# A change to a kernel

A Trainium2 kernel in Tile for eight cores. Each change is traced through the code before it is run; then its result is given, and at the end why.

## The inputs

From the reference program:

~~~python
D_MODEL = 1024
BATCH = 1
SEQ = 512
DEPTH = 1
GRID_W = 64
HEAD_DIM = 64
NA_HEADS = 8
NA_WIN_H = 8
NA_WIN_W = 16
GQA_HEADS = 8
GQA_KV_HEADS = 2
Q_BLOCK = 128
ROPE_THETA = 10000.0
PEER_HEADS = 8
PEER_NKEYS = 128
PEER_EXPERTS = PEER_NKEYS * PEER_NKEYS
PEER_QDIM = 256
PEER_HALF = PEER_QDIM // 2
PEER_TOPK = 16
PEER_CHUNK = 128
EPS = 1e-6
NA_WIDTH = NA_HEADS * HEAD_DIM
GQA_Q_WIDTH = GQA_HEADS * HEAD_DIM
GQA_KV_WIDTH = GQA_KV_HEADS * HEAD_DIM
IN_SPLITS = (NA_WIDTH, NA_WIDTH, NA_WIDTH, GQA_Q_WIDTH, GQA_KV_WIDTH, GQA_KV_WIDTH, D_MODEL, D_MODEL)
IN_WIDTH = sum(IN_SPLITS)
IN_SPLIT_POINTS = tuple(int(p) for p in np.cumsum(IN_SPLITS)[:-1])
kernel_name = "hybrid_natten_gqa_peer_encoder"
_drawn_inputs = setup_float32
def setup_float32(seed: int = 0) -> dict:
    key = jax.random.key(0)
    ks = jax.random.split(key, 16)
    f32 = jnp.float32
    nrm = lambda k, shape, scale: jax.random.normal(k, shape, f32) * scale
    return {
        "x": nrm(ks[0], (BATCH, SEQ, D_MODEL), 1.0),
        "norm1_g": 1.0 + nrm(ks[1], (DEPTH, D_MODEL), 0.1),
        "w_in": nrm(ks[2], (DEPTH, D_MODEL, IN_WIDTH), D_MODEL ** -0.5),
        "na_rpb": nrm(ks[3], (DEPTH, NA_HEADS, 2 * NA_WIN_H - 1, 2 * NA_WIN_W - 1), 0.5),
        "gqa_q_norm_g": 1.0 + nrm(ks[4], (DEPTH, HEAD_DIM), 0.1),
        "gqa_k_norm_g": 1.0 + nrm(ks[5], (DEPTH, HEAD_DIM), 0.1),
        "w_proj_a": nrm(ks[6], (DEPTH, NA_WIDTH, D_MODEL), NA_WIDTH ** -0.5),
        "w_proj_b": nrm(ks[7], (DEPTH, GQA_Q_WIDTH, D_MODEL), GQA_Q_WIDTH ** -0.5),
        "w_out": nrm(ks[8], (DEPTH, D_MODEL, D_MODEL), D_MODEL ** -0.5),
        "norm2_g": 1.0 + nrm(ks[9], (DEPTH, D_MODEL), 0.1),
        "peer_w_q": nrm(ks[10], (DEPTH, D_MODEL, PEER_HEADS * PEER_QDIM), D_MODEL ** -0.5),
        "peer_sub_keys": nrm(ks[11], (DEPTH, PEER_HEADS, 2, PEER_NKEYS, PEER_HALF), PEER_HALF ** -0.5),
        "peer_u": nrm(ks[12], (DEPTH, PEER_EXPERTS, D_MODEL), D_MODEL ** -0.5),
        "peer_v": nrm(ks[13], (DEPTH, PEER_EXPERTS, D_MODEL), PEER_HEADS ** -0.5),
        "norm_f_g": 1.0 + nrm(ks[14], (D_MODEL,), 0.1),
    }
def setup_float32(seed=0):
    import zlib
    import numpy as np
    out = dict(_drawn_inputs(seed))
    spreads = {}
    factors = {'gqa_q_norm_g': 4.656, 'gqa_k_norm_g': 4.395}
    for name, (base, spread) in spreads.items():
        noise = np.random.default_rng([zlib.crc32(name.encode()), seed]).standard_normal(out[name].shape)
        drawn = base * np.exp(spread * noise) if base else spread * noise
        out[name] = jnp.asarray(drawn.astype(out[name].dtype))
    for name, factor in factors.items():
        out[name] = (out[name] * factor).astype(out[name].dtype)
    return out
def setup_inputs():
    return {k: jnp.asarray(v).astype(jnp.bfloat16) for k, v in setup_float32(0).items()}
~~~

## The kernel

This version passes the check below. Parts that the changes do not touch are left out, as marked.

~~~python
import numpy as np
import ml_dtypes
from concourse import mybir
import concourse.bass as bass
from concourse.kernels.custom_comms.mesh import tile_mesh_alltoall_device, tile_mesh_allgather_device
BF = mybir.dt.bfloat16
F32 = mybir.dt.float32
U32 = mybir.dt.uint32
I32 = mybir.dt.int32
SYNC = mybir.DependencyInfo(mybir.DependencyClass.Sync, mybir.DependencyReason.DATA)
ALL = [list(range(8))]
A8 = ("core_a", "core_b", "hbm")
ACT = mybir.ActivationFunctionType
OP = mybir.AluOpType
AX = mybir.AxisListType
NEG = -1e30
EPS = 1e-6
def input_shard_spec():
    return {
        "na_rpb": (None, A8, None, None),
        "peer_w_q": (None, None, A8),
        "peer_sub_keys": (None, A8, None, None, None),
    }
def _tables():
    bf = ml_dtypes.bfloat16
    inv = 10000.0 ** (-np.arange(16, dtype=np.float32) / 16)
    t = np.arange(512)
    ang = np.stack([(t // 64)[:, None] * inv, (t % 64)[:, None] * inv], 1).astype(np.float32)
    cos, sin = np.cos(ang), np.sin(ang)
    c = np.stack([cos, cos], 2).reshape(512, 64)
    s = np.stack([-sin, sin], 2).reshape(512, 64)
    rope = np.stack([c, s], 1).reshape(4, 128, 2, 64).transpose(1, 2, 0, 3)
    q = np.arange(64)
    st = np.clip(q - 8, 0, 48)
    win = (q[None, :] >= st[:, None]) & (q[None, :] < st[:, None] + 16)
    msk = np.where(win, 0.0, NEG).astype(np.float32)
    msk = np.concatenate([msk[::-1], msk[::-1]], 0)
    xch = np.kron(np.eye(2, dtype=np.float32), np.eye(64, dtype=np.float32)[::-1])
    iota = np.broadcast_to(np.arange(128, dtype=np.float32), (128, 128))
    cb = np.concatenate([np.eye(128, dtype=np.float32), np.ones((128, 128), np.float32), iota, msk, xch, np.tile(np.eye(16, dtype=np.float32), (8, 1)), np.tile(np.eye(4, dtype=np.float32), (32, 1))], 1)
    return np.ascontiguousarray(rope, dtype=np.float32), cb.astype(bf)
def kernel(tc, ins, outs):
    nc = tc.nc
    V, S, T, P = nc.vector, nc.scalar, nc.tensor, nc.gpsimd
    rope_np, cb_np = _tables()
    rope_d = nc.inline_tensor(rope_np, name="ropetab")
    cb_d = nc.inline_tensor(cb_np, name="cbtab")
    pid = nc.sync.partition_id()
    kvo = (pid // 4) * 64
    with (
        tc.sbuf_pool(name="sb", bufs=1) as sb,
        tc.psum_pool(name="ps", bufs=1) as ps,
        tc.tile_pool(name="dr", bufs=1, space=bass.MemoryType.DRAM) as dr,
        tc.manual_schedule(),
    ):
        esz = {BF: 2, F32: 4, U32: 4, I32: 4}
        MX = {}
        cur = {"k": 0, "a": 0, "w": 0, "q": 0, "u": 0}
        K0 = 16384
        base = {"k": 0, "t": K0, "u": K0 + 32768, "q": K0 + 65536, "w": K0 + 98304, "a": K0 + 131072}
        def mk(name, shape, dt, reg, at=None):
            n = int(np.prod(shape[1:])) * esz[dt]
            n = (n + 31) // 32 * 32
            if at is None:
                at = cur[reg]
                cur[reg] += n
            MX[reg] = max(MX.get(reg, (0, '')), (at + n, name))
            return sb.tile(shape, dt, name=name, tag=name, offset=base[reg] + at)
        def mt(name):
            return ps.tile([128, 1024], BF, name=name, tag="mm", bufs=6)
        def tp(name):
            return ps.tile([128, 1024], BF, name=name, tag="tp", bufs=2)
        def mm(name):
            return ps.tile([128, 512], F32, name=name, tag="mm", bufs=6)
        def bcast(ap, shape):
            return ap.to_broadcast(shape)
        cb = mk("cb", [128, 596], BF, "k")
        ident, ones, iota, wmask, xchg = cb[:, 0:128], cb[:, 128:256], cb[:, 256:384], cb[:, 384:448], cb[:, 448:576]
        seld = (cb[:, 576:592], cb[:, 592:596])
        gro = mk("gro", [24, 128], BF, "k")
        gcol = mk("gcol", [128, 24], F32, "k")
        g1f, g2f, gff = gcol[:, 0:8], gcol[:, 8:16], gcol[:, 16:24]
        iou = mk("iou", [128, 128], U32, "k")
        code = mk("code", [128, 80], U32, "k")
        keys = mk("keys", [128, 2, 128], BF, "k")
        KT = mk("KT", [128, 2, 128], BF, "k")
        x1T = mk("x1T", [128, 8, 64], F32, "k")
        xownT = mk("xownT", [128, 8, 64], BF, "k")
        xown = mk("xown", [64, 1024], BF, "k")
        x = mk("x", [128, 4, 1024], BF, "a")
        xT = mk("xT", [128, 8, 512], BF, "a")
        wr = mk("wr", [128, 8, 640], BF, "a")
        whi = mk("whi", [128, 8, 128], BF, "a")
        xgT = mk("xgT", [128, 8, 512], BF, "a")
        wlo = mk("wlo", [128, 8, 128], BF, "a")
        ropet = mk("ropet", [128, 2, 4, 64], F32, "a")
        gqk = mk("gqk", [128, 2, 64], BF, "a")
        ropeC = mk("ropeC", [128, 4, 2, 64], F32, "a")
        ropeS = mk("ropeS", [128, 4, 2, 64], F32, "a")
        T2 = mk("T2", [128, 14, 64], BF, "a")
        zrow = mk("zrow", [128, 128], BF, "a")
        wab = mk("wab", [128, 8, 1024], BF, "w")
        wout = mk("wout", [128, 8, 1024], BF, "w")
        un = [mk(f"un{i}", [128, 4, 1024], BF, "u") for i in range(4)]
        uT = sb.tile([128, 8, 2048], BF, name="uT", tag="uT", offset=base["t"])
        wq = mk("wq", [128, 8, 256], BF, "q")
        epst = mk("epst", [128, 1], F32, "k")
        zd = dr.tile([15, 128], BF, name="zd")
        xin = ins["x"][0].rearrange("(a p) d -> p a d", p=128)
        w_in = ins["w_in"][0].rearrange("(n p) c -> p n c", p=128)
        def expert_rows(name, i):
            return ins[name][0, bass.ds(pid * 2048 + i * 512, 512), :].rearrange("(i p) d -> p i d", p=128)
        D = nc.sync.dma_start
        def wload(lo, n, off):
            D(out=wr[:, :, lo:lo + n], in_=w_in[:, :, bass.ds(off, n)])
        gains = [ins["norm1_g"][0], ins["norm2_g"][0], ins["norm_f_g"]]
        def gload(j):
            D(out=gro[j * 8:j * 8 + 8, :], in_=gains[j].rearrange("(n p) -> n p", p=128))
        D(out=x[:, 0, :], in_=xin[:, 0, :])
        D(out=cb[:], in_=cb_d[:, :])
        D(out=x[:, 1, :], in_=xin[:, 1, :])
        for j in range(3):
            gload(j)
        for a in range(2, 4):
            D(out=x[:, a, :], in_=xin[:, a, :])
        wload(128, 64, pid * 64 + 1536)
        wload(192, 64, kvo + 2048)
        D(out=ropet[:], in_=rope_d[:, :, :, :])
        for j, g in enumerate(("gqa_q_norm_g", "gqa_k_norm_g")):
            D(out=gqk[:, j, :], in_=ins[g][0:1, :].to_broadcast([128, 64]))
        P.memset(zrow[0:15, :], NEG)
        D(out=zrow[0:15, 48:79], in_=ins["na_rpb"][0, 0])
        wload(0, 64, pid * 64)
        wload(64, 64, pid * 64 + 512)
        D(out=zd[:, :], in_=zrow[0:15, :])
        wload(256, 64, kvo + 2176)
        wload(320, 64, pid * 64 + 1024)
        for rr in range(2):
            z0 = zd[1 - rr:15 - rr, :]
            D(out=T2[64 * rr:64 * rr + 64, :, :], in_=bass.AP(z0.tensor, z0.offset, [[1, 64], [128, 14], [1, 64]]))
        wload(384, 256, pid * 256 + 2304)
        wo_in = ins["w_out"][0].rearrange("(n p) d -> p n d", p=128)
        D(out=wab[0:64], in_=ins["w_proj_a"][0].rearrange("(r p) d -> p r d", p=64))
        D(out=wab[64:128], in_=ins["w_proj_b"][0].rearrange("(r p) d -> p r d", p=64))
        D(out=xown[:], in_=ins["x"][0, bass.ds(pid * 64, 64), :])
        D(out=keys[:], in_=ins["peer_sub_keys"][0, 0].rearrange("p n c -> n p c"))
        for j in range(2):
            D(out=wout[:, :, j * 512:(j + 1) * 512], in_=wo_in[:, :, j * 512:(j + 1) * 512])
        D(out=wq[:], in_=ins["peer_w_q"][0].rearrange("(n p) c -> p n c", p=128))
        LNEXP = "natural_log_exp_and_others"
        def rsqrt(out, in_, scale=1.0):
            S.activation(out, in_, ACT.Ln, bias=epst[:], scale=scale)
            S.activation(out, out, ACT.Exp, scale=-0.5)
        junk = mk("junk", [128, 512], BF, "k")
        V.memset(junk[:], 0.0)
        jn = [0]
        def warm(n):
            jn[0] += 1
            z = mm(f"warm{jn[0]}")
            for _ in range(n):
                T.matmul(z[:], lhsT=junk[:, 0:128], rhs=junk[:], start=True, stop=True)
        P.memset(epst[:], EPS)
        S.preload_act_table_set(LNEXP)
        P.iota(iou[:], [[1, 128]], base=0, channel_multiplier=0)
        P.iota(code[:, 0:64], [[16, 8], [1, 8]], base=0, channel_multiplier=0)
        P.iota(code[:, 64:72], [[1, 8]], base=8, channel_multiplier=0)
        P.iota(code[:, 72:80], [[16, 8]], base=128, channel_multiplier=0)
        ssq = mk("ssq", [128, 4], F32, "k")
        sqj = mk("sqj", [128, 1024], BF, "t", at=0)
        rstd = mk("rstd", [128, 4], F32, "k")
        vv = mk("vv", [128, 8], F32, "k")
        vt_ = mk("vt_", [128, 8], F32, "k")
        Rb = mk("Rb", [128, 512], F32, "a")
        warm(6)
        def x_t(a, t):
            for n in range(8):
                T.transpose(t[:, n * 128:(n + 1) * 128], x[:, a, n * 128:(n + 1) * 128], ident)
            V.tensor_copy(xT[:, :, a * 128:(a + 1) * 128], t[:].rearrange("p (n t) -> p n t", n=8))
        def ssum(a):
            S.activation(sqj[:], x[:, a, :], ACT.Square, accum_out=ssq[:, a:a + 1])
        def w_split(n):
            if n % 3 == 2:
                P.tensor_scalar(whi[:, n, :], wr[:, n, 128:256], g1f[:, n:n + 1], None, OP.mult)
            else:
                S.activation(whi[:, n, :], wr[:, n, 128:256], ACT.Copy, scale=g1f[:, n:n + 1])
            V.scalar_tensor_tensor(wlo[:, n, :], wr[:, n, 128:256], g1f[:, n:n + 1], whi[:, n, :], OP.mult, OP.subtract)
        def xgs(n):
            V.tensor_scalar(xgT[:, n, :], xT[:, n, :], g1f[:, n:n + 1], None, OP.mult)
        x_t(0, tp("xt0"))
        x_t(1, tp("xt1"))
        gtp = mt("gtp")
        T.transpose(gtp[:, 0:24], gro[:], ident[0:24, 0:24])
        V.tensor_copy(gcol[:], gtp[:, 0:24])
        x_t(2, mt("xt2"))
        x_t(3, mt("xt3"))
        for a in range(4):
            ssum(a)
        warm(4)
        for n in range(8):
            w_split(n)
        CS = [128, 4, 64]
        for j in range(2):
            P.tensor_tensor(ropeC[:, :, j, :], ropet[:, 0], gqk[:, j, :].unsqueeze(1).to_broadcast(CS), OP.mult)
        for h in range(2):
            for j in range(2):
                P.tensor_tensor(
                    ropeS[:, :, j, :].rearrange("p a (s h i) -> p a s h i", s=2, h=2)[:, :, :, h, :],
                    ropet[:, 1].rearrange("p a (s h i) -> p a s h i", s=2, h=2)[:, :, :, h, :],
                    gqk[:, j, :].rearrange("p (s h i) -> p s h i", s=2, h=2)[:, :, 1 - h, :].unsqueeze(1).to_broadcast([128, 4, 2, 16]), OP.mult)
        T2f = T2[:].rearrange("p x w -> p (x w)")
        Vt = mk("Vt", [128, 4, 128], BF, "a")
        qk32 = mk("qk32", [128, 4, 2, 64], F32, "a")
        sq32 = mk("sq32", [128, 8, 64], F32, "a", at=0)
        kn = mk("kn", [128, 4, 64], F32, "a", at=2048)
        t1 = mk("t1", [128, 4, 2, 64], F32, "a", at=4096)
        t2 = mk("t2", [128, 4, 2, 64], F32, "a", at=6144)
        ms = mk("ms", [128, 4, 2], F32, "k")
        xn = mk("xn", [128, 8, 512], BF, "t", at=2048)
        rq = mk("rq", [128, 4], F32, "k")
        r2 = mk("r2", [128, 4], F32, "k")
        qkaT = mk("qkaT", [128, 2, 512], BF, "a")
        qaT, kaT = qkaT[64:128, 0, :], qkaT[64:128, 1, :]
        sendY = mk("sendY", [128, 8, 64], BF, "a")
        sendG = mk("sendG", [128, 8, 128], BF, "a")
        X1 = mk("X1", [128, 4, 2, 64], BF, "a")
        X2 = mk("X2", [128, 4, 2, 64], BF, "a")
        X3 = mk("X3", [128, 4, 64], BF, "a")
        nat = [mm(f"nat{a}") for a in range(4)]
        def nat_mm(a, n):
            for w, st, sp in ((whi, n == 0, False), (wlo, False, n == 7)):
                T.matmul(nat[a][:, 0:128], lhsT=xT[:, n, a * 128:(a + 1) * 128], rhs=w[:, n, :], start=st, stop=sp)
        for n in range(8):
            for a in range(3):
                nat_mm(a, n)
        for n in range(8):
            nat_mm(3, n)
        def nat_out(a):
            S.copy(qk32[:, a].rearrange("p j d -> p (j d)"), nat[a][:, 0:128])
        def nat_sq(h):
            S.activation(sq32[:, 4 * h:4 * h + 4], qk32[:, 2 * h:2 * h + 2].rearrange("p a j d -> p (a j) d"), ACT.Square)
        def rope_c(h):
            a2 = slice(2 * h, 2 * h + 2)
            V.tensor_tensor(t1[:, a2], qk32[:, a2], ropeC[:, a2], OP.mult)
        def rope_s(eng, h, k):
            a2 = slice(2 * h, 2 * h + 2)
            v = [z[:, a2].rearrange("p a j (s h i) -> p (a j s) h i", s=2, h=2) for z in (t2, qk32, ropeS)]
            eng.tensor_tensor(v[0][:, :, k, :], v[1][:, :, 1 - k, :], v[2][:, :, k, :], OP.mult)
        def rope_add(h):
            a2 = slice(2 * h, 2 * h + 2)
            V.tensor_tensor(t1[:, a2], t1[:, a2], t2[:, a2], OP.add)
        def ms_sum(h):
            V.tensor_reduce(ms[:, 2 * h:2 * h + 2, :].rearrange("p a j -> p (a j)"), sq32[:, 4 * h:4 * h + 4], AX.X, OP.add)
        rsqrt(rstd[:], ssq[:], 1.0 / 1024)
        for n in range(5, 8):
            S.activation(xgT[:, n, :], xT[:, n, :], ACT.Copy, scale=g1f[:, n:n + 1])
        for a in range(3):
            nat_out(a)
        nat_sq(0)
        nat_out(3)
        nat_sq(1)
        for n in range(5):
            xgs(n)
        rsb = mk("rsb", [128, 2, 4], BF, "k")
        V.tensor_copy(rsb[:, 0], rstd[:])
        V.tensor_tensor(rsb[:, 1], rstd[:], rsb[:, 0], OP.subtract)
        rbp = mm("rbp")
        for a in range(4):
            for h in range(2):
                T.matmul(rbp[:, a * 128:(a + 1) * 128], lhsT=rsb[:, h, a:a + 1].to_broadcast([128, 128]), rhs=ident, start=(h == 0), stop=(h == 1))
        V.scalar_tensor_tensor(r2[:], rstd[:], 1.0 / 64, rstd[:], OP.mult, OP.mult)
        rope_c(0)
        ms_sum(0)
        rope_s(P, 0, 0)
        rope_s(P, 0, 1)
        rope_add(0)
        rope_s(P, 1, 0)
        P.tensor_tensor(T2[:], T2[:], wmask.unsqueeze(1).to_broadcast([128, 14, 64]), OP.add)
        rope_c(1)
        ms_sum(1)
        rope_s(V, 1, 1)
        V.tensor_tensor(ms[:], ms[:], r2[:].unsqueeze(2).to_broadcast([128, 4, 2]), OP.mult)
        rsqrt(ms[:], ms[:])
        rope_add(1)
        V.tensor_tensor(ms[:], ms[:], rstd[:].unsqueeze(2).to_broadcast([128, 4, 2]), OP.mult)
        S.copy(Rb[:], rbp[:])
        S.copy(X1[:, :, 0, :], t1[:, :, 0, :])
        V.tensor_tensor(kn[:], t1[:, :, 1, :], ms[:, :, 1:2].to_broadcast([128, 4, 64]), OP.mult)
        V.tensor_copy(X2[:, :, 0, :], kn[:])
        P.tensor_tensor(X1[:, :, 1, :], t1[:, :, 0, :], X1[:, :, 0, :], OP.subtract)
        V.tensor_copy(X2[:, :, 1, :], X2[:, :, 0, :])
        V.tensor_tensor(X3[:], kn[:], X2[:, :, 0, :], OP.subtract)
        for n in range(8):
            P.tensor_tensor(xn[:, n, :], xgT[:, n, :], Rb[:], OP.mult)
        V.tensor_scalar(rq[:], ms[:, :, 0], 0.125, None, OP.mult)
        pq = mm("pqk")
        for n in range(8):
            T.matmul(pq[:], lhsT=wr[:, n, 0:128], rhs=xgT[:, n, :], start=(n == 0), stop=(n == 7))
        vps = {}
        def v_proj(h, lo=0, hi=16):
            if lo == 0:
                vps[h] = ps.tile([128, 512], F32, name=f"vps{h}", tag="tp", bufs=2)
            z = vps[h]
            for an in range(lo, hi):
                    a, n = 2 * h + an // 8, an % 8
                    T.matmul(z[:, (a % 2) * 128:(a % 2 + 1) * 128], lhsT=xgT[:, n, a * 128:(a + 1) * 128], rhs=wr[:, n, 256:384], start=(n == 0), stop=(n == 7))
        def v_out(h):
            for a in (2 * h, 2 * h + 1):
                S.activation(Vt[:, a, :], vps[h][:, (a % 2) * 128:(a % 2 + 1) * 128], ACT.Copy, scale=rstd[:, a:a + 1])
        X1T = mk("X1T", [128, 512], BF, "a")
        X2T = mk("X2T", [128, 512], BF, "a")
        X3T = mk("X3T", [64, 512], BF, "a")
        Pm = [mk(f"Pm{i}", [128, 4, 512], BF, "q", at=8192 + i * 4096) for i in range(2)]
        PT = [mk(f"PT{i}", [128, 4, 4, 128], BF, "a", at=8192 + i * 4096) for i in range(2)]
        nmx = mk("nmx", [128, 2, 4], F32, "k")
        sm = mk("sm", [128, 4, 2], F32, "k")
        yn = mk("yn", [128, 4, 128], BF, "a", at=26624)
        spt = {}
        def scores(j, ats=(0, 1)):
            js = slice(j * 128, (j + 1) * 128)
            for at in ats:
                spt[at, j] = mm(f"s{at}{j}")
            if 0 in ats:
                T.matmul(spt[0, j][:], lhsT=qaT[:, js], rhs=kaT, start=True, stop=False)
            if 1 in ats:
                T.matmul(spt[1, j][:], lhsT=X1T[0:64, js], rhs=X3T[:], start=True, stop=False)
                T.matmul(spt[1, j][:], lhsT=X1T[:, js], rhs=X2T[:], start=False, stop=True)
            if 0 in ats:
                T.matmul(spt[0, j][:], lhsT=xchg, rhs=T2f[:, (6 - 2 * j) * 64:(14 - 2 * j) * 64], start=False, stop=True)
        def smax(at, j):
            V.tensor_reduce(nmx[:, at, j:j + 1], spt[at, j][:], AX.X, OP.max, negate=True)
            if at == 1:
                V.tensor_tensor(nmx[:, 1, j:j + 1], nmx[:, 1, j:j + 1], rq[:, j:j + 1], OP.mult)
        def sexp(at, j):
            S.activation(Pm[at][:, j, :], spt[at, j][:], ACT.Exp, bias=nmx[:, at, j:j + 1], scale=rq[:, j:j + 1] if at else 1.0, accum_out=sm[:, j, at:at + 1])
        def ptr(at, j0, nj, ev):
            t = mt(f"pt{at}{j0}")
            for j in range(nj):
                for k in range(4):
                    T.transpose(t[:, (j * 4 + k) * 128:(j * 4 + k + 1) * 128], Pm[at][:, j0 + j, k * 128:(k + 1) * 128], ident)
            ev(PT[at][:, j0:j0 + nj].rearrange("p j k q -> p (j k q)"), t[:, 0:nj * 512])
        def av(at, py, js):
            for j in js:
                for k in range(4):
                    T.matmul(py[:, j * 64:j * 64 + 64], lhsT=PT[at][:, j, k, :], rhs=Vt[:, k, 64 - at * 64:128 - at * 64], start=(k == 0), stop=(k == 3))
        def norm_y(at, py):
            V.tensor_tensor(yn[:, :, at * 64:at * 64 + 64], py[:, 0:256].rearrange("p (j d) -> p j d", d=64),
                            sm[:, :, at:at + 1].to_broadcast([128, 4, 64]), OP.mult)
        uev = [0]
        def u_tile(i, eng, pool=tp):
            t = pool(f"ut{i}")
            for n in range(8):
                T.transpose(t[:, n * 128:(n + 1) * 128], un[i // 4][:, i % 4, n * 128:(n + 1) * 128], ident)
            (S.copy if eng else V.tensor_copy)(uT[:, :, i * 128:(i + 1) * 128], t[:].rearrange("p (n e) -> p n e", n=8))
        def gate_mm(gi, pg, lo=0, hi=8):
            for n in range(lo, hi):
                last = T.matmul(pg[:], lhsT=wr[:, n, 384 + gi * 128:512 + gi * 128], rhs=xn[:, n, :], start=(n == 0), stop=(n == 7))
            return last
        def gate_tanh(gi, pg):
            return S.activation(sendG[:, :, gi * 64:64 + gi * 64], pg[:].rearrange("p (s t) -> p s t", s=8), ACT.Tanh, scale=0.5)
        v_proj(0)
        v_proj(1, 0, 4)
        tx2 = mt("tx2")
        tx3 = mt("tx3")
        tx1 = mt("tx1")
        for a in range(4):
            T.transpose(tx1[:, a * 128:(a + 1) * 128], X1[:, a].rearrange("p j d -> p (j d)"), ident)
        for a in range(4):
            T.transpose(tx2[:, a * 128:(a + 1) * 128], X2[:, a].rearrange("p j d -> p (j d)"), ident)
        for a in range(4):
            T.transpose(tx3[0:64, a * 128:(a + 1) * 128], X3[:, a], ident)
        v_proj(1, 4, 16)
        V.scalar_tensor_tensor(qaT, pq[0:64, :], 0.125, Rb[0:64, :], OP.mult, OP.mult)
        V.tensor_copy(X1T[:], tx1[:, 0:512])
        S.copy(X2T[:], tx2[:, 0:512])
        V.tensor_copy(X3T[:], tx3[0:64, 0:512])
        V.tensor_tensor(kaT, pq[64:128, :], Rb[64:128, :], OP.mult)
        v_out(0)
        v_out(1)
        scores(0, (1,))
        scores(1, (1,))
        smax(1, 0)
        sexp(1, 0)
        smax(1, 1)
        sexp(1, 1)
        scores(0, (0,))
        scores(1, (0,))
        smax(0, 0)
        sexp(0, 0)
        scores(2)
        smax(0, 1)
        sexp(0, 1)
        smax(1, 2)
        sexp(1, 2)
        scores(3)
        smax(0, 2)
        sexp(0, 2)
        smax(1, 3)
        sexp(1, 3)
        smax(0, 3)
        sexp(0, 3)
        S.preload_act_table(ACT.Tanh)
        ptr(1, 0, 2, V.tensor_copy)
        ptr(0, 0, 2, V.tensor_copy)
        pg0 = mm("pg0")
        gate_mm(0, pg0, 0, 1)
        ptr(1, 2, 2, V.tensor_copy)
        gate_mm(0, pg0, 1, 3)
        ptr(0, 2, 2, V.tensor_copy)
        V.reciprocal(sm[:], sm[:])
        py1 = mm("py1")
        py0 = mm("py0")
        gate_mm(0, pg0, 3, 4)
        av(0, py0, (0, 1))
        av(1, py1, range(4))
        norm_y(1, py1)
        av(0, py0, (2, 3))
        norm_y(0, py0)
        gate_mm(0, pg0, 4, 8)
        pg1 = mm("pg1")
        t = tp("yt")
        for j in range(4):
            T.transpose(t[:, j * 128:(j + 1) * 128], yn[:, j, :], ident)
        V.tensor_copy(sendY[:], t[:, 0:512].rearrange("p (s t) -> p s t", s=8))
        gating = gate_mm(1, pg1, 0, 2)
        gate_mm(1, pg1, 2, 8)
        gate_tanh(0, pg0)
        gated = gate_tanh(1, pg1)
        recvY = mk("recvY", [128, 8, 64], BF, "a", at=4096)
        recvG = mk("recvG", [128, 8, 128], BF, "a", at=5120)
        with tc.collective(replica_groups=ALL, shared_outs=[recvY[:], recvG[:]], sems=2) as cc:
            incs = [cc.remote_dma_broadcast_einops(o[:], i[:], remote_sem=q, rearrange="R P S F -> S P R F")
                    for o, i, q in ((recvY, sendY, cc.sems[0]), (recvG, sendG, cc.sems[1]))]
            for o, q, n in zip((recvY, recvG), cc.sems, incs):
                cc.wait_inc(q, n, acquire=[o[:]])
        for i, sl, after in ((0, slice(0, 2), gating), (0, slice(2, 4), gated), (1, slice(0, 4), None), (2, slice(0, 2), None)):
            l1 = D(out=un[i][:, sl], in_=expert_rows("peer_u", i)[:, sl])
            if after is not None:
                tc.add_manual_dep(l1.ins, after.ins.name, SYNC, reason="load order")
        S.preload_act_table_set(LNEXP)
        cur["a"] = 40960
        m1 = mk("m1", [128, 2, 256], F32, "a")
        m2 = mk("m2", [128, 2, 256], F32, "a")
        mT = mk("mT", [128, 8, 64], BF, "a")
        for h in range(2):
            pa, pb = mm(f"pa{h}"), mm(f"pb{h}")
            hs = slice(4 * h, 4 * h + 4)
            for n in range(4):
                for r in range(8):
                    for pz, lo in ((pa, 0), (pb, 64)):
                        T.matmul(pz[:, n * 64:(n + 1) * 64], lhsT=wab[lo:lo + 64, r, (4 * h + n) * 128:(4 * h + n + 1) * 128], rhs=recvY[lo:lo + 64, r, :], start=(r == 0), stop=(r == 7))
            V.scalar_tensor_tensor(m1[:, h].rearrange("p (r t) -> p r t", r=2), recvG[:, 2 * h:2 * h + 2, :], 1.0, pa[:, 0:256].rearrange("p (r t) -> p r t", r=2), OP.add, OP.mult)
            V.scalar_tensor_tensor(m2[:, h].rearrange("p (r t) -> p r t", r=2), recvG[:, 4 + 2 * h:6 + 2 * h, :], 1.0, pb[:, 0:256].rearrange("p (r t) -> p r t", r=2), OP.add, OP.mult)
            V.tensor_tensor(mT[:, hs].rearrange("p r t -> p (r t)"), m1[:, h], m2[:, h], OP.add)
        t = mt("xo")
        for n in range(8):
            T.transpose(t[:, n * 64:(n + 1) * 64], xown[:, n * 128:(n + 1) * 128], ident[0:64, 0:64])
        S.copy(xownT[:].rearrange("p n t -> p (n t)"), t[:, 0:512])
        t = mt("kt")
        for k in range(2):
            T.transpose(t[:, k * 128:(k + 1) * 128], keys[:, k, :], ident)
        S.copy(KT[:].rearrange("p k n -> p (k n)"), t[:, 0:256])
        sqb = mk("sqb", [128, 8, 64], BF, "a")
        x1g = mk("x1g", [128, 8, 64], F32, "a")
        pss = mm("pss")
        pxs = [mm(f"px{h}") for h in range(2)]
        def px_mm(h, k0):
            for n in range(4):
                for k in range(k0, k0 + 4):
                    T.matmul(pxs[h][:, n * 64:(n + 1) * 64], lhsT=wout[:, k, (4 * h + n) * 128:(4 * h + n + 1) * 128], rhs=mT[:, k, :], start=(n == 0 and k == 0), stop=(n == 3 and k == 7))
        u_tile(0, 1, mt)
        px_mm(0, 0)
        px_mm(1, 0)
        u_tile(1, 1, mt)
        for h in range(2):
            hs = slice(4 * h, 4 * h + 4)
# ... lines 476 to 491 left out
        for i in range(2, 6):
            u_tile(i, (i + 1) % 2, mt)
        xg = mk("xg", [128, 8, 8, 64], BF, "a", at=0)
        xgh = [xg[:, :, 4 * h:4 * h + 4, :].rearrange("p r n t -> p r (n t)") for h in range(2)]
# ... lines 496 to 500 left out
        tc.add_manual_dep(l2.ins, normed.ins.name, SYNC, reason="load order")
        D(out=un[3][:], in_=expert_rows("peer_u", 3))
        for i in range(6, 10):
            u_tile(i, (i + 1) % 2, mt)
        NG = 20
        DC = [(20, 12), (32, 16), (48, 16)]
        NT = (12, 32)
# ... lines 508 to 514 left out
        qT = mk("qT", [128, 2, 4, 128], BF, "a")
        pqq = [mm(f"pq{p}") for p in range(2)]
        for h in range(2):
            for p in range(2):
# ... lines 519 to 526 left out
        def own_rows(b):
            for h in range(2):
                pxb = mm(f"pxb{b}{h}")
                for n in range(4):
                    T.matmul(pxb[:, n * 128:(n + 1) * 128], lhsT=x1rep[b][:, 4 * h + n, :], rhs=ident, start=True, stop=True)
                S.copy(xnb[b][:, h * 512:(h + 1) * 512], pxb[:])
        own_rows(0)
        act = mk("act", [128, 16, 352], BF, "a", at=8192)
        def rt(name, shape, dt):
            return mk(name, shape, dt, "a")
# ... lines 537 to 557 left out
        def key_scores(ch):
            psc = pscs[ch] = mm(f"psc{ch}")
            for m in range(2):
                for p in range(2):
                    g = m * 2 + p
                    T.matmul(psc[:, g * 128:(g + 1) * 128], lhsT=qT[:, p, 2 * ch + m], rhs=KT[:, p, :], start=True, stop=True)
        def top_keys(ch):
            d = rtt[ch]
            sc, tmp, v = d["sc"], d["tmp"], d["v16"]
            scf = sc[:].bitcast(F32)
            V.scalar_tensor_tensor(sc[:], pscs[ch][:].bitcast(U32).rearrange("p (g n) -> p g n", g=4), 0xFFFFFF80,
                                   iou[:].unsqueeze(1).to_broadcast([128, 4, 128]), OP.bitwise_and, OP.bitwise_or)
            for g in range(4):
                V.max(v[:, g, 0:8], scf[:, g, :])
            for g in range(4):
                V.match_replace(tmp[:, g, :], v[:, g, 0:8], scf[:, g, :], -3e38)
            for g in range(4):
                V.max(v[:, g, 8:16], tmp[:, g, :])
# ... lines 576 to 599 left out
        def pairs_tanh(ch):
            d = rtt[ch]
            S.activation(d["th"][:], d["dif"][:], ACT.Tanh, scale=0.5)
        def decode(ch):
            d = rtt[ch]
# ... lines 605 to 620 left out
        def idx_out(ch):
            d = rtt[ch]
            t = tp(f"ix{ch}")
            ms_ = (1,) if ch == 0 else (0, 1)
            for q in range(3):
# ... lines 626 to 639 left out
        GB = [(0, 16), (16, 4)]
# ... lines 641 to 644 left out
        def split_rows():
            V.tensor_copy(jg[:].rearrange("p h (q k) -> p q h k", q=3), rtt[0]["ijg"][0:32, 1].rearrange("p q (h k) -> p q h k", h=4))
        def send_idx0():
            d = rtt[0]
            with tc.collective(replica_groups=ALL, shared_outs=[xq[0][:], xq[1][:], d["idx"][:]], sems=3) as cc:
                incs = [cc.remote_dma_broadcast_einops(xq[0][:], d["ijg"][:, 0].rearrange("p q k -> p (q k)"), remote_sem=cc.sems[0], rearrange="R (a S t) f -> S (R a t) f", sizes=dict(a=4, t=4)),
                        cc.remote_dma_broadcast_einops(xq[1][:], jg[:], remote_sem=cc.sems[1], rearrange="R (S t) h f -> S (R h t) f", sizes=dict(t=4)),
                        cc.remote_dma_broadcast_einops(d["idx"][:].rearrange("p q t -> p (q t)"), d["snd"][:].rearrange("p s q t -> p s (q t)"), remote_sem=cc.sems[2], rearrange="R k S f -> S (R k) f")]
                for o, q, n in zip((xq[0], xq[1], d["idx"]), cc.sems, incs):
                    cc.wait_inc(q, n, acquire=[o[:]])
        def gather_rows():
            for b, (lo, n) in enumerate(GB):
                z = V.scalar_tensor_tensor(gidx[:, lo:lo + n], xq[b][:, 0:n], 128.0, xq[b][:, n:2 * n], OP.mult, OP.add)
            return z
        def send_idx1():
            d = rtt[1]
            tile_mesh_alltoall_device(tc, d["idx"][:].rearrange("p q t -> p (q t)"), d["snd"][:].rearrange("p s q t -> p s (q t)"), "R k S f -> S (R k) f", replica_groups=ALL)
        def gather(dst, name, lo, hi):
            for k in range(lo, hi):
                P.indirect_dma_start(dst[k][:], None, ins[name][0], bass.IndirectOffsetOnAxis(ap=gidx[:, k:k + 1], axis=0))
        def dots(lo, hi, split=()):
            for k in range(lo, hi):
                xb = xnb[k // 16]
                if k in split:
                    V.tensor_tensor(ug[k][:], ug[k][:], xb[:], OP.mult)
                    S.activation(ug[k][:], ug[k][:], ACT.Copy, accum_out=actg[:, k:k + 1])
                else:
                    V.scalar_tensor_tensor(ug[k][:], ug[k][:], 1.0, xb[:], OP.mult, OP.mult, accum_out=actg[:, k:k + 1])
        def gathered_hidden():
            S.activation(actg[:], actg[:], ACT.Gelu)
            for b, (lo, n) in enumerate(GB):
                V.tensor_tensor(hg[:, lo:lo + n], actg[:, lo:lo + n], xq[b][:, 2 * n:3 * n], OP.mult)
                V.tensor_tensor(hsel[b][:], hg[:, lo:lo + n].unsqueeze(2).to_broadcast([128, n, n]), seld[b].unsqueeze(1).to_broadcast([128, n, n]), OP.mult)
        gs = [mk(f"gsend{c}", [128, 8, 16, n], BF, "q", at=c * 4096) for c, (_, n) in enumerate(DC)]
        gr = [mk(f"grecv{c}", [128, 8, 16, n], BF, "q", at=12288 + c * 4096) for c, (_, n) in enumerate(DC)]
        def sel(c, q):
            n = DC[c][1]
            off = 16 * (c == 2)
            return rtt[min(c, 1)]["idx"][:, q, off:off + n].unsqueeze(1).to_broadcast([128, 128, n])
        def onehot_a(c):
            return V.tensor_tensor(Aoh[c][:], iotaF[:, :, 0:DC[c][1]], sel(c, 0), OP.is_equal)
        def onehot_b(c):
            V.tensor_tensor(Boh[c][:], iotaF[:, :, 0:DC[c][1]], sel(c, 1), OP.is_equal)
            V.tensor_tensor(Boh[c][:], Boh[c][:], sel(c, 2), OP.mult)
        def build_mm(c):
            for b in range(DC[c][1] // 4):
                pg = mm(f"pG{c}{b}")
                for k in range(4):
                    tt = b * 4 + k
                    T.matmul(pg[:, k * 128:(k + 1) * 128], lhsT=Boh[c][:, :, tt], rhs=Aoh[c][:, :, tt], start=True, stop=True)
                S.copy(gs[c][:].rearrange("p s i t -> p (s i) t")[:, :, b * 4:(b + 1) * 4], pg[:].rearrange("p (t i) -> p i t", t=4))
        def send_g(ch):
            tile_mesh_alltoall_device(tc, gr[ch][:].rearrange("p r i t -> p r (i t)"), gs[ch][:].rearrange("p s i t -> p s (i t)"), replica_groups=ALL)
        def act_tiles(lo, hi):
            for i in range(lo, hi):
                pz = mm(f"pact{i}")
                for n in range(8):
                    T.matmul(pz[:, 0:352].rearrange("p (r t) -> p r t", r=8), lhsT=uT[:, n, i * 128:(i + 1) * 128], rhs=xg[:, :, n, NG:64], start=(n == 0), stop=(n == 7))
                S.activation(act[:, i, :], pz[:, 0:352], ACT.Gelu)
# ... lines 704 to 706 left out
        FT = [28, 36]
# ... lines 708 to 716 left out
        def gate_act(c, qs=range(4)):
            lo, n = DC[c]
            for q in qs:
                V.tensor_tensor(
                    hid[c][:, q * 4:q * 4 + 4, :].rearrange("p i (r t) -> p i r t", r=8),
                    act[:, q * 4:q * 4 + 4, :].rearrange("p i (r t) -> p i r t", r=8)[:, :, :, lo - NG:lo - NG + n],
                    gr[c][:, :, q * 4:q * 4 + 4, :].rearrange("p r i t -> p i r t"), OP.mult)
        def experts(c, lo, hi, ev, between={}):
            po = mm(f"po{c}{lo}")
            w = 8 * DC[c][1]
            for dd in range(lo, hi):
                if dd in between:
                    between[dd]()
                for i in range(16):
                    T.matmul(po[:, (dd - lo) * w:(dd - lo + 1) * w], lhsT=vt[i // 4][:, i % 4, dd * 128:(dd + 1) * 128], rhs=hid[c][:, i, :], start=(i == 0), stop=(i == 15))
            ev(osend[c][:, :, lo:hi, :], po[:, 0:(hi - lo) * w].rearrange("p (n s t) -> p s n t", n=hi - lo, s=8))
        pgo = {}
        def gathered_experts(lo, hi):
            if lo == 0:
                pgo[0] = mm("pgo")
            for k in range(lo, hi):
                b = k // 16
                c0, n = GB[b]
                for dd in range(8):
                    T.matmul(pgo[0][:, dd * NG + c0:dd * NG + c0 + n], lhsT=vg[k][:, dd * 128:(dd + 1) * 128], rhs=hsel[b][:, k - c0, :], start=(k == 0 and dd == 0), stop=(k == NG - 1 and dd == 7))
        def send_o(c):
            tile_mesh_alltoall_device(tc, orv[c][:], osend[c][:].rearrange("p s n t -> p s (n t)"), replica_groups=ALL)
        def fin_reduce(c):
            lo, n = DC[c]
            o = fin[c // 2]["x2"][:, :, lo - NG:lo - NG + n] if c < 2 else fin[1]["x2"][:, :, NG:NG + n]
            V.tensor_reduce(o, orv[c][:].rearrange("p r (n t) -> p n t r", n=8), AX.X, OP.add)
        def fin_x2(c, lo, hi, tok, src=None):
            x2 = fin[c]["x2"][:, :, lo:hi]
            V.tensor_tensor(x2, x2 if src is None else src, x1T[:, :, tok:tok + hi - lo], OP.add)
        def fin_sq(c):
            f = fin[c]
            S.activation(f["sq"][:], f["x2"][:], ACT.Square)
            V.tensor_tensor(f["x2g"][:], f["x2"][:], gff.unsqueeze(2).to_broadcast([128, 8, FT[c]]), OP.mult)
        def fin_norm():
            f = fin[0]
            n = FT[0]
            p2 = mm("pf0")
            for k in range(8):
                T.matmul(p2[:, 0:n], lhsT=ones, rhs=f["sq"][:, k, :], start=(k == 0), stop=(k == 7))
            rsqrt(f["rs"][:], p2[:, 0:n], 1.0 / 1024)
            V.tensor_tensor(f["yl"][:, :, 0:n], f["x2g"][:], f["rs"][:].unsqueeze(1).to_broadcast([128, 8, n]), OP.mult)
        def fin_out():
            f = fin[0]
            n = FT[0]
            t = tp("yt0")
            for k in range(8):
                q, nn = k // 2, k % 2
                T.transpose(t[q * 32:(q + 1) * 32, nn * 128:(nn + 1) * 128], f["yl"][:, k, :], ident, tile_position=(0, q * 32))
            V.tensor_copy(f["ys"][:], t[:, 0:256])
            tile_mesh_allgather_device(tc, yr[0][:], f["ys"][:], "R P F -> S P R F", replica_groups=ALL)
            ov = outs[0][0].rearrange("(r t) (q f) -> q t r f", r=8, q=4)
            for q in range(4):
                D(out=ov[q, NG:NG + n], in_=yr[0][q * 32:q * 32 + n])
        def fin_last():
            f = fin[1]
            n = FT[1]
            p2 = mm("pf1")
            for k in range(8):
                T.matmul(p2[0:n, 0:1], lhsT=f["sq"][:, k, :], rhs=ones[:, 0:1], start=(k == 0), stop=(k == 7))
            rs = f["rs"][0:n, 0:1]
            S.activation(rs, p2[0:n, 0:1], ACT.Ln, bias=epst[0:n], scale=1.0 / 1024)
            S.activation(rs, rs, ACT.Exp, scale=-0.5)
            ts = [tp(f"yt1{h}") for h in range(2)]
            for h in range(2):
                for k in range(4):
                    T.transpose(ts[h][0:n, k * 128:(k + 1) * 128], f["x2g"][:, 4 * h + k, :], ident)
            ys = [f["ys"][:, h * 512:(h + 1) * 512] for h in range(2)]
            V.tensor_scalar(ys[0], ts[0][0:n, 0:512], rs, None, OP.mult)
            S.activation(ys[1], ts[1][0:n, 0:512], ACT.Copy, scale=rs)
            with tc.collective(replica_groups=ALL, shared_outs=[z[:] for z in yr[1]], sems=2) as cc:
                incs = [cc.remote_dma_broadcast_einops(yr[1][h][:], ys[h], remote_sem=cc.sems[h], repeat="R P F -> S P R F") for h in range(2)]
# ... lines 793 to 798 left out
        SC = S.copy
# ... lines 800 to 824 left out
        for i in range(4):
            l3 = D(out=vt[i][:], in_=expert_rows("peer_v", i))
            if i == 3:
                tc.add_manual_dep(l3.ins, rows.ins.name, SYNC, reason="load order")
# ... lines 829 to 891 left out
~~~

## The check

Each version is built for the chip and then run in the instruction-level simulator with its race detector on. The run must end, and the outputs must be finite and agree with the reference within bounds. A version can fail by a data race, a semaphore race, a deadlock, NaN or inf, wrong values, a read of memory that it has not written, or a refusal by the build. The simulator fills memory that was never written with NaN and refuses most reads of bytes that still belong to an earlier tile. Tile gives a tile its slot at its first write; tiles of one tag take their slots in the order in which the code first writes them, while other ready work may be reordered; a deadlock over slots is found when the kernel is built.

## Change 1, to the kernel above

~~~diff
--- before.py
+++ after.py
@@ -115,17 +115,17 @@
             D(out=wr[:, :, lo:lo + n], in_=w_in[:, :, bass.ds(off, n)])
         gains = [ins["norm1_g"][0], ins["norm2_g"][0], ins["norm_f_g"]]
         def gload(j):
-            D(out=gro[j * 8:j * 8 + 8, :], in_=gains[j].rearrange("(n p) -> n p", p=128))
-        D(out=x[:, 0, :], in_=xin[:, 0, :])
-        D(out=cb[:], in_=cb_d[:, :])
-        D(out=x[:, 1, :], in_=xin[:, 1, :])
+            S.dma_start(out=gro[j * 8:j * 8 + 8, :], in_=gains[j].rearrange("(n p) -> n p", p=128))
+        for a in range(2):
+            S.dma_start(out=x[:, a, :], in_=xin[:, a, :])
         for j in range(3):
             gload(j)
-        for a in range(2, 4):
-            D(out=x[:, a, :], in_=xin[:, a, :])
+        D(out=cb[:], in_=cb_d[:, :])
         wload(128, 64, pid * 64 + 1536)
         wload(192, 64, kvo + 2048)
+        D(out=x[:, 2, :], in_=xin[:, 2, :])
         D(out=ropet[:], in_=rope_d[:, :, :, :])
+        D(out=x[:, 3, :], in_=xin[:, 3, :])
         for j, g in enumerate(("gqa_q_norm_g", "gqa_k_norm_g")):
             D(out=gqk[:, j, :], in_=ins[g][0:1, :].to_broadcast([128, 64]))
         P.memset(zrow[0:15, :], NEG)
@@ -191,13 +191,27 @@
         gtp = mt("gtp")
         T.transpose(gtp[:, 0:24], gro[:], ident[0:24, 0:24])
         V.tensor_copy(gcol[:], gtp[:, 0:24])
-        x_t(2, mt("xt2"))
-        x_t(3, mt("xt3"))
-        for a in range(4):
+        for a in range(2):
             ssum(a)
-        warm(4)
+        warm(3)
+        nat = [mm(f"nat{a}") for a in range(4)]
+        def nat_mm(a, n):
+            for w, st, sp in ((whi, n == 0, False), (wlo, False, n == 7)):
+                T.matmul(nat[a][:, 0:128], lhsT=xT[:, n, a * 128:(a + 1) * 128], rhs=w[:, n, :], start=st, stop=sp)
         for n in range(8):
             w_split(n)
+        for n in range(4):
+            for a in range(2):
+                nat_mm(a, n)
+        x_t(2, tp("xt2"))
+        for n in range(4, 8):
+            for a in range(2):
+                nat_mm(a, n)
+        x_t(3, tp("xt3"))
+        for a in range(2, 4):
+            for n in range(8):
+                nat_mm(a, n)
+        ssum(2)
         CS = [128, 4, 64]
         for j in range(2):
             P.tensor_tensor(ropeC[:, :, j, :], ropet[:, 0], gqk[:, j, :].unsqueeze(1).to_broadcast(CS), OP.mult)
@@ -225,15 +239,6 @@
         X1 = mk("X1", [128, 4, 2, 64], BF, "a")
         X2 = mk("X2", [128, 4, 2, 64], BF, "a")
         X3 = mk("X3", [128, 4, 64], BF, "a")
-        nat = [mm(f"nat{a}") for a in range(4)]
-        def nat_mm(a, n):
-            for w, st, sp in ((whi, n == 0, False), (wlo, False, n == 7)):
-                T.matmul(nat[a][:, 0:128], lhsT=xT[:, n, a * 128:(a + 1) * 128], rhs=w[:, n, :], start=st, stop=sp)
-        for n in range(8):
-            for a in range(3):
-                nat_mm(a, n)
-        for n in range(8):
-            nat_mm(3, n)
         def nat_out(a):
             S.copy(qk32[:, a].rearrange("p j d -> p (j d)"), nat[a][:, 0:128])
         def nat_sq(h):
@@ -250,15 +255,17 @@
             V.tensor_tensor(t1[:, a2], t1[:, a2], t2[:, a2], OP.add)
         def ms_sum(h):
             V.tensor_reduce(ms[:, 2 * h:2 * h + 2, :].rearrange("p a j -> p (a j)"), sq32[:, 4 * h:4 * h + 4], AX.X, OP.add)
+        nat_out(0)
+        nat_out(1)
+        nat_sq(0)
+        ssum(3)
         rsqrt(rstd[:], ssq[:], 1.0 / 1024)
-        for n in range(5, 8):
-            S.activation(xgT[:, n, :], xT[:, n, :], ACT.Copy, scale=g1f[:, n:n + 1])
-        for a in range(3):
-            nat_out(a)
-        nat_sq(0)
+        nat_out(2)
         nat_out(3)
         nat_sq(1)
-        for n in range(5):
+        rope_c(0)
+        ms_sum(0)
+        for n in range(8):
             xgs(n)
         rsb = mk("rsb", [128, 2, 4], BF, "k")
         V.tensor_copy(rsb[:, 0], rstd[:])
@@ -268,8 +275,6 @@
             for h in range(2):
                 T.matmul(rbp[:, a * 128:(a + 1) * 128], lhsT=rsb[:, h, a:a + 1].to_broadcast([128, 128]), rhs=ident, start=(h == 0), stop=(h == 1))
         V.scalar_tensor_tensor(r2[:], rstd[:], 1.0 / 64, rstd[:], OP.mult, OP.mult)
-        rope_c(0)
-        ms_sum(0)
         rope_s(P, 0, 0)
         rope_s(P, 0, 1)
         rope_add(0)
~~~

### Trace

1. The diff, hunk by hunk.
 - Loads: `gload` and the loads of `x[:, 0]` and `x[:, 1]` move to `S.dma_start`; `cb`, `x[:, 2]` and `x[:, 3]` stay on `D`, reordered among `wload` and `ropet`. Buffers: `x`, `gro`, `cb`.
 - Head of the compute: `x_t(2)` and `x_t(3)` move from tag "mm" to tag "tp" and in between the `nat_mm` loops; `ssum(0)`, `ssum(1)`, `warm(3)`, then `nat` (four "mm" banks), then `ssum(2)`.
 - The old `nat` block is deleted.
 - Tail: `nat_out(0)`, `nat_out(1)`, `nat_sq(0)`, `ssum(3)`, `rsqrt`, `nat_out(2)`, `nat_out(3)`, `nat_sq(1)`, `rope_c(0)`, `ms_sum(0)`, eight `xgs` on Vector. Buffers: `qk32`, `sq32`, `x`, `sqj`, `ssq`, `t1`, `ms`, `xgT`.
 - `rope_c(0)` and `ms_sum(0)` are removed from their later place.

2. Are the new DMAs legal? `S.dma_start(out=x[:, a, :], in_=xin[:, a, :])` moves 128 × 1024 bf16 to bf16 with no cast. The Trainium skill's page "DMA: Bandwidth & Descriptors" lists plain copies from the Scalar queue as hardware-generated ones, with only cast and accumulate tied to GpSimd. The gain rows are bf16 [8,128] into `gro[0:8]`, `[8:16]`, `[16:24]`, as before. All four `x` slices are still loaded once each, and `gro` and `cb` once. The readers `T.transpose(... x[:, a ...], ident)` and `gtp` take their waits from the tile history, so a different issuing queue does not remove an edge.

3. Does the "mm" tag still rotate? First writes now run warm1, gtp, warm2, nat0, nat1, nat2, nat3, rbp, pqk. With six slots: 0, 1, 2, 3, 4, 5, then nat3 needs a released slot. Warm1 has only its own matmuls, and gtp is read by `V.tensor_copy(gcol[:], ...)` before `w_split`. So nat3 gets a slot, rbp another and pqk a third; none needs a nat bank to be read out by an instruction behind it. The order nat0, nat1, then nat2, nat3 in the loops matches the order of the `mm` calls.

4. Does the "tp" tag rotate? First writes: xt0, xt1, xt2, xt3, then vps0. The tag has two slots. xt2 waits for the copy of xt0 on Vector, which stands before any `w_split`. xt3 waits for the copy of xt1, likewise. vps0 and vps1 wait for the copies of xt2 and xt3. Vector reaches those copies after the eight `scalar_tensor_tensor` of `w_split`, which need `gcol`, `wr` and `whi`, all produced earlier. This closes.

5. Do the products read data that exists? First trip n=0, a=0: `lhsT=xT[:, 0, 0:128]`, written by `x_t(0)`; `whi[:, 0]`, `wlo[:, 0]` by `w_split(0)`. Middle trip n=4, a=1: `xT[:, 4, 128:256]` from `x_t(1)`. Last, a=3, n=7: `xT[:, 7, 384:512]` from `x_t(3)`, which precedes that loop. Each bank starts with whi at n=0 and stops with wlo at n=7, and each nat has its own bank. The sums are unchanged.

6. Are `ssq` and `rstd` complete? The four columns are written by `ssum(0)`, `(1)`, `(2)` and `(3)`; `rsqrt(rstd[:], ssq[:], ...)` stands after `ssum(3)`. All four are there. `sqj` is rewritten by each and never read, on one strict-FIFO engine with tracked dependencies.

7. What does moving `ssum(3)` behind `nat_sq(0)` do to memory? The offsets in region "a": `x` is [128, 4, 1024] bf16, 8192 bytes at 0..8192. `sq32 = mk("sq32", [128, 8, 64], F32, "a", at=0)` takes 0..2048. `kn` is 2048..3072, `t1` 4096..6144, `t2` 6144..8192. So all four lie inside `x`, placed by `offset=base[reg] + at`; `x` and `sq32` are separate tiles in the same bytes.

8. Which accesses of `x` remain when `sq32` is first written? Readers of `x`: the transposes of `x_t(0..3)`, and `ssum(0..3)`. In the old order every `ssum` came before any write to `sq32`, since the loop `for a in range(4): ssum(a)` stood well ahead of `nat_sq(0)`. Now the order on Scalar is `nat_out(0)`, `nat_out(1)`, `nat_sq(0)`, `ssum(3)`. `nat_sq(0)` does `S.activation(sq32[:, 0:4], ...)`, the first write of `sq32`; `ssum(3)` does `S.activation(sqj[:], x[:, 3, :], ...)`, still a read of `x`.

9. Is that harmless because the bytes differ? `nat_sq(0)` writes bytes 0..1024, and `ssum(3)` reads 6144..8192. As plain data nothing is overwritten. But a tile gets its memory at its first write, and an earlier tile gives up its memory through one release per tile that depends on all of its accessors. `x` is a single tile, not four, so its release waits for `ssum(3)`. The allocation of `sq32` needs that release.

10. Follow the cycle. `nat_sq(0)` needs `sq32` placed; that needs `x` released; that needs `ssum(3)` finished. `ssum(3)` follows `nat_sq(0)` on the Scalar queue, and under `tc.manual_schedule()` the written order holds. The Trainium skill's PSUM page calls the Scalar queue strict FIFO, so `ssum(3)` cannot pass a blocked `nat_sq(0)`. Neither can proceed. Were the tracking by byte ranges instead, this would close; the printed lines never use a tile after another tile that shares its bytes has been written, so they show no such permission.

11. Do the others over `x` repeat it? `t1` is first written by `rope_c(0)` on Vector, later than `ssum(3)` and on another engine; it only waits. `t2` and `kn` are later still. `xT` is overlaid by `PT` much later. The fault is confined to `sq32`.

12. Remaining moves. `xgs(5..7)` go from Scalar to Vector with the same operands. `rope_c(0)` reads `qk32[:, 0:2]` from `nat_out(0)` and `nat_out(1)` and `ropeC` from GpSimd. `ms_sum(0)` reads what `nat_sq(0)` writes. No new cross-wait arises there.

13. Weighing: loads, PSUM slots, products and sums all close. One order does not: the first write of `sq32` precedes the last read of `x`, on the same in-order engine, while `sq32` needs the bytes of `x` released. That holds on every schedule and should appear as a slot deadlock at build time. The residual doubt is whether an offset overlap is tracked per byte.

Verdict before the run: it deadlocks (chance of passing: 13 in 100).

### Result

The version deadlocked.

~~~text
concourse.bass_interp.DeadlockException: Deadlock detected!
Tile t2_334 (needed by I-377, InstTensorTensor from kernel.py::252) is waiting for a slot of tag 't2' (without tag= or offset=, a tile's tag is its name) of pool 'sb' (bufs=1); live tiles on the bytes of that tag's free slots: x_116.
Tile sq32_331 (needed by I-347, InstActivation from kernel.py::245) is waiting for a slot of tag 'sq32' (without tag= or offset=, a tile's tag is its name) of pool 'sb' (bufs=1); live tiles on the bytes of that tag's free slots: x_116.
Tile t1_333 (needed by I-354, InstTensorTensor from kernel.py::248) is waiting for a slot of tag 't1' (without tag= or offset=, a tile's tag is its name) of pool 'sb' (bufs=1); live tiles on the bytes of that tag's free slots: x_116.
If tiles on the same bytes must be live at the same time, give one of them other bytes, for example with offset= or a larger ring window.
Core 0, ins I-348, InstActivation from kernel.py::180 deadlocked waiting for instruction I-347, InstActivation from kernel.py::245 to start in instruction I-348
Core 0, ins I-349, InstActivation from kernel.py::152 deadlocked waiting for instruction I-348, InstActivation from kernel.py::180 to complete in instruction I-349
Core 0, ins I-350, InstActivation from kernel.py::153 deadlocked waiting for instruction I-349, InstActivation from kernel.py::152 to complete in instruction I-350
Core 0, ins I-351, InstTensorCopy from kernel.py::243 deadlocked waiting for instruction I-350, InstActivation from kernel.py::153 to start in instruction I-351
Core 0, ins I-352, InstTensorCopy from kernel.py::243 deadlocked waiting for instruction I-351, InstTensorCopy from kernel.py::243 to start in instruction I-352
Core 0, ins I-353, InstActivation from kernel.py::245 deadlocked waiting for instruction I-352, InstTensorCopy from kernel.py::243 to complete in instruction I-353
[cut]
~~~

## Trying a fix

Steps 8 to 10 found it. I-347 at line 245 is `nat_sq(0)`, whose sq32_331 waits for live x_116; I-348 at line 180 is `ssum(3)`, the last reader of `x`, waiting for I-347. t1_333 and t2_334 wait on x_116 too. The repair can read `x` first.

~~~diff
--- before.py
+++ after.py
@@ -258,6 +258,6 @@
         nat_out(0)
         nat_out(1)
+        ssum(3)
         nat_sq(0)
-        ssum(3)
         rsqrt(rstd[:], ssq[:], 1.0 / 1024)
         nat_out(2)
~~~

With `ssum(3)` ahead of `nat_sq(0)`, every reader of `x` comes before the first write of `sq32`, and neither `t1` nor `t2` is needed by a reader of `x`. The transposes of `x_t(3)` need only the release of xt1. Six "mm" and two "tp" slots still rotate, and no byte is added. What remains is a second fault hidden by the first, such as one tied to the moved loads; none shows in the printed lines. Chance of passing: 90 in 100.

The patched version passed the check.

The pass confirms that the order of `ssum(3)` and `nat_sq(0)` was the fault; the patched version was not run on a chip. The patch cures it: `nat_sq(0)` now follows the last read of `x` on Scalar, and it had to wait for that read in any case, since `sq32` gets its bytes only when all uses of `x` are done. The forecast's "need only the release of xt1" is false: those transposes also need the loads of `x[:, 3, :]` and `cb`.

## Why change 1 failed

A tile placed by offset gets its bytes at its first write, once every use of the earlier tile on them is done; overlapping tiles keep the program order of their first writes. The release covers the whole tile, so bytes that no remaining read touches are not freed early. In the passing kernel all four `ssum` stood before `nat_sq(0)`.

The build stops while the instructions are being ordered, so no program exists and nothing reaches a chip.

The trace in hindsight. Steps 7 to 10 decided it. The result settles the doubt left in steps 10 and 13: an offset overlap is tracked by whole tile, not per byte range. The patched version passed with the same overlay, so sharing bytes with `x` was sound once its last read came first.

To carry over. When a change moves a read of a tile later, look up which later tiles are placed by offset on its bytes, and check that the read does not now have to wait for the first write of one of them, be it through one in-order engine or through a chain of waits over several.
